# A change to a kernel

A Trainium2 kernel in Tile for eight cores. Each change is traced through the code before it is run; then its result is given, and at the end why.

## The inputs

From the reference program:

~~~python
D_MODEL = 1024
BATCH = 1
SEQ = 256
DEPTH = 2
GRID_W = 64
SSM_WIDTH = D_MODEL
SSM_GROUP = 16
SSM_GROUPS = SSM_WIDTH // SSM_GROUP
SSM_STATE = 64
SSM_DIRS = 2
LOG_STEP_MIN = math.log(1e-3)
LOG_STEP_MAX = math.log(1e-1)
N_HEADS = 16
N_KV_HEADS = 4
HEAD_DIM = D_MODEL // N_HEADS
Q_PER_KV = N_HEADS // N_KV_HEADS
ROPE_AXIS_DIM = HEAD_DIM // 2
ROPE_THETA = 10000.0
ATTN_BLOCK = 128
QKV_WIDTH = (N_HEADS + 2 * N_KV_HEADS) * HEAD_DIM
D_FF = ((8 * D_MODEL // 3 + 127) // 128) * 128
N_EXPERTS = 8
TOP_K = 2
D_FF_EXPERT = 7 * D_MODEL // 2
N_EVEN = (DEPTH + 1) // 2
N_ODD = DEPTH // 2
NORM_EPS = 1e-6
kernel_name = "hybrid_s5_axial_gqa_moe_encoder"
~~~

## The kernel

This version passes the check below. Parts that the changes do not touch are left out, as marked.

~~~python
import math
from contextlib import nullcontext
import numpy as np
import concourse.bass as bass
from concourse import mybir
F32 = mybir.dt.float32
F16 = mybir.dt.float16
BF = mybir.dt.bfloat16
ACT = mybir.ActivationFunctionType
OP = mybir.AluOpType
AX = mybir.AxisListType
ALL = ("core_a", "core_b", "hbm")
GROUPS = [list(range(8))]
EPS = 1e-6
TWO_PI = 6.283184
NS = (96, 104, 112, 120, 128, 136, 144, 152, 160, 176, 192, 224, 256)
def input_shard_spec():
    return {
        "ssm_w_in": (None, None, ALL),
        "ssm_lambda_re": (None, None, ALL, None),
        "ssm_lambda_im": (None, None, ALL, None),
        "ssm_log_step": (None, None, ALL),
        "ssm_b_re": (None, None, ALL, None, None),
        "ssm_b_im": (None, None, ALL, None, None),
        "ssm_c_re": (None, None, ALL, None, None),
        "ssm_c_im": (None, None, ALL, None, None),
        "ssm_d": (None, ALL),
        "ssm_w_glu": (None, None, ALL),
        "ssm_w_out": (None, None, ALL),
        "ffn_w_gate": (None, None, ALL),
        "ffn_w_up": (None, None, ALL),
        "ffn_w_down": (None, None, ALL),
        "attn_w_out": (None, None, ALL),
        "moe_w_gate": (None, ALL, None, None),
        "moe_w_up": (None, ALL, None, None),
        "moe_w_down": (None, ALL, None, None),
    }
def _tables():
    eye = np.eye(128)
    ones = np.ones((128, 128))
    blk = np.kron(np.eye(2), np.ones((64, 64)))
    rot = np.zeros((128, 128))
    for m in range(0, 128, 2):
        rot[m + 1, m] = -1.0
        rot[m, m + 1] = 1.0
    j = np.arange(256)
    t = (j % 32) * 8 + j // 32
    row, col = t // 64, t % 64
    freqs = 10000.0 ** (-np.arange(0, 32, 2, dtype=np.float64) / 32)
    ang = np.concatenate([row[:, None] * freqs, col[:, None] * freqs], axis=1)
    d = (np.arange(128) % 64) // 2
    cosT = np.cos(ang)[:, d].T
    sinT = np.sin(ang)[:, d].T
    mask = np.kron(np.eye(8), np.ones((16, 1)))
    tri = np.triu(np.ones((128, 128)), 1)
    iota = np.tile(np.concatenate([np.arange(256), np.array(NS[:-1]) + 0.5]), (128, 1))
    half = np.concatenate([eye, ones, blk, rot, cosT, sinT, mask, tri, iota], axis=1).astype(np.float16)
    k8 = np.arange(8)
    c32 = np.arange(32)
    fwd_s, bwd_s = 8 - k8, k8 + 1
    fwd_o, bwd_o = k8, 7 - k8
    fa = np.concatenate([fwd_s - 8, fwd_o, [1], 8 * c32])
    ba = np.concatenate([bwd_s - 8, bwd_o, [1], 8 * (31 - c32)])
    fm = np.concatenate([fwd_s, fwd_o, [1]])
    bm = np.concatenate([bwd_s, bwd_o, [1]])
    f = np.concatenate([fa, fm])
    b = np.concatenate([ba, bm])
    expo = np.concatenate([np.tile(f, (64, 1)), np.tile(b, (64, 1))], axis=0)
    full = np.concatenate([eye, expo], axis=1).astype(np.float32)
    return half, full
def kernel(tc, ins, outs):
    nc = tc.nc
    out = outs[0]
    V, S, T, G = nc.vector, nc.scalar, nc.tensor, nc.gpsimd
# ... lines 75 to 77 left out
    pid = nc.sync.partition_id()
    ctx = []
    def pool(name, bufs=1, side="left"):
        cm = tc.sbuf_pool(name=name, bufs=bufs, side=side)
        ctx.append(cm)
        return cm.__enter__()
    base = pool("base")
    cur = [base]
    def tl(shape, dtype, name, p=None, tag=None):
        return (p or cur[0]).tile(shape, dtype, name=name, tag=tag or name)
    def open_pool(name):
        cm = tc.sbuf_pool(name=name, bufs=1, side="right", reuse_waits="tile")
        cur[0] = cm.__enter__()
        return cm
    hs = pool("hs", 2)
    agp = pool("agp", 2)
    ep1 = pool("e1", 3)
    ep1_cm = ctx[-1]
    wp_cm = tc.sbuf_pool(name="weights", bufs=1, side="right")
    wp = wp_cm.__enter__()
    ph1 = open_pool("ph1")
    wm_cm = tc.psum_pool(name="psW", bufs=1)
    wmp = wm_cm.__enter__()
    ps_cm = tc.psum_pool(name="psA", bufs=7)
    psp = ps_cm.__enter__()
    cnt = [0]
    def ps(shape, dtype=F32):
        cnt[0] += 1
        return psp.tile(shape, dtype, name=f"ps{cnt[0]}", tag="bank")
# ... lines 107 to 118 left out
    ident = half[:, 0:128]
    ones = half[:, 128:256]
# ... lines 121 to 125 left out
    tri = half[:, 1032:1160]
    iota = half[:, 1160:1416]
    lims = half[:, 1416:1416 + len(NS) - 1]
# ... lines 129 to 138 left out
    for i, nm in enumerate(("ssm_b_re", "ssm_b_im")):
        for d in range(2):
            nc.sync.dma_start(out=bt[64 * d:64 * d + 64, i], in_=ins[nm][0, d].rearrange("g p s -> p g s"))
    for i, nm in enumerate(("ssm_c_re", "ssm_c_im")):
        nc.sync.dma_start(out=ct[:, i], in_=ins[nm][0].rearrange("d g s p -> (g s) d p"))
    dsk = tl([128, 1], BF, "dsk")
    G.dma_start(out=dsk[:], in_=ins["ssm_d"][0].rearrange("(p o) -> p o", o=1))
# ... lines 146 to 157 left out
    wqkv = tl([128, 8, 320], BF, "wqkv", wp)
    wq_d = ins["attn_w_qkv"][0].rearrange("(k p) n -> p k n", p=128)
    nc.sync.dma_start(out=wqkv[:, :, 0:128], in_=wq_d[:, :, bass.ds(pid * 128, 128)])
    kvh = pid // 2
    for dst in (128, 192):
        nc.sync.dma_start(out=wqkv[:, :, dst:dst + 64], in_=wq_d[:, :, bass.ds(kvh * 64 + 1024, 64)])
    nc.sync.dma_start(out=wqkv[:, :, 256:320], in_=wq_d[:, :, bass.ds(kvh * 64 + 1280, 64)])
    qkg = tl([128, 2], BF, "qkg", wp)
    for i, nm in enumerate(("attn_q_gain", "attn_k_gain")):
        for d in range(2):
            G.dma_start(out=qkg[64 * d:64 * d + 64, i:i + 1], in_=ins[nm][0].rearrange("(p o) -> p o", o=1))
    w_ao = tl([128, 8, 128], BF, "w_ao", wp)
    nc.sync.dma_start(out=w_ao[:], in_=ins["attn_w_out"][0].rearrange("(k p) n -> p k n", p=128))
    w_rt = tl([128, 8, 8], BF, "w_rt", base)
    nc.sync.dma_start(out=w_rt[:], in_=ins["moe_w_router"][0].rearrange("(k p) n -> p k n", p=128))
    experts = []
    def alloc_chunk(c, p):
        wg = p.tile([128, 2, 8, 512], BF, name=f"wg{c}", tag="wg")
        wd = p.tile([128, 4, 1024], BF, name=f"wd{c}", tag="wd")
        experts.append((wg, wd))
    def load_piece(n, after=None):
        c, j = n // 3, n % 3
        wg, wd = experts[c]
        cs = slice(512 * c, 512 * c + 512)
        if j < 2:
            dst = wg[:, j]
            src = ins[("moe_w_gate", "moe_w_up")[j]][0, 0, :, cs]
            first = wg[0:1, j, 0, 0:1]
        else:
            dst = wd[:]
            src = ins["moe_w_down"][0, 0, cs]
            first = wd[0:1, 0, 0:1]
        if after is not None and lead[0] is None:
            V.tensor_copy(first, after)
        with tc.issue_after(lead[0].ins) if lead[0] is not None else nullcontext():
            d = nc.sync.dma_start(out=dst, in_=src.rearrange("(k p) n -> p k n", p=128))
        if after is not None:
            lead[0] = d
    def load_pieces(lo, hi, after):
        lead[0] = None
        for n in range(lo, hi):
            load_piece(n, after)
    lead = [None]
    for c in range(3):
        alloc_chunk(c, ep1)
    for n in range(3):
        load_piece(n)
    S.preload_act_table_set("natural_log_exp_and_others")
    eps = tl([128, 1], F32, "eps", base)
    V.memset(eps[:], EPS)
    identb = tl([128, 128], BF, "identb", base)
    V.tensor_copy(identb[:], ident)
    onesb = tl([128, 128], BF, "onesb", base)
    V.memset(onesb[:], 1.0)
    def gain(l, i):
        o = (l * 4 + i) * 8
        return gT[:, o:o + 8]
    pidv = nc.vector.partition_id()
    def table(name, *after):
        if not after:
            S.preload_act_table_set(name)
            return
        with tc.issue_after(after[-1].ins):
            S.preload_act_table_set(name)
    def rsqrt_mean(dst, src, n, bias=None):
        S.activation(dst, src, ACT.Ln, bias=eps[:] if bias is None else bias, scale=1.0 / n)
        return S.activation(dst, dst, ACT.Exp, scale=-0.5)
    wbank = wmp.tile([128, 512], F32, name="wbank", tag="w")
    def warm(n, after):
        with tc.issue_after(after.ins):
            for _ in range(n):
                T.matmul(wbank[:], lhsT=ident, rhs=half[:, 0:512], start=True, stop=True)
    def spread(r, name, dtype=F16, tag="spread"):
        d = tl([128, 2, 128], dtype, "d" + name, tag=tag + ("b" if dtype == BF else ""))
        for t in range(2):
            V.tensor_scalar(d[:, t], ident, r[:, t:t + 1], None, OP.mult)
        return d
    def bcast(r, name, permute=False):
        d = spread(r, name)
        p = ps([128, 256])
        T.matmul(p[:], lhsT=ones, rhs=d[:].rearrange("p t c -> p (t c)"), start=True, stop=True)
        o = tl([128, 256], F16, "o" + name)
        if permute:
            S.copy(o[:].rearrange("p (t c) -> p t c", t=8), p[:].rearrange("p (c t) -> p t c", t=8))
        else:
            S.copy(o[:], p[:])
        return o
    def allgather(mine, name, width=256):
        every = agp.tile([128, 8, width], F16, name=name, tag="ag")
        with tc.collective(replica_groups=GROUPS, shared_outs=[every[:]], sems=1) as cc:
            (recv,) = cc.sems
            inc = cc.remote_dma_broadcast_einops(every[:], mine, remote_sem=recv, repeat="R p f -> S p R f")
            cc.wait_inc(recv, inc, acquire=[every[:]])
        return every
    NST = 4
    def prepare_send(hT, name):
        hown = tl([128, 256], F16, "hown" + name, tag="hown")
        V.tensor_copy(hown[:].unsqueeze(1), hT[:, bass.ds(pidv, 1), :])
        sq = tl([128, NST, 256], BF, "sq" + name, tag="sqs")
        V.tensor_tensor(sq[:, 3], hown[:], hown[:], OP.mult)
        return hown, sq
    def send(pm, l, i, prep, name):
        hown, sq = prep
        g = gown[:, l * 4 + i:l * 4 + i + 1]
        pay = tl([128, 256], F16, "pay" + name, tag="pay")
        V.tensor_scalar(pay[:], pm, g, None, OP.mult)
        S.activation(sq[:, 0], pm, ACT.Square)
        V.tensor_tensor(sq[:, 1], pay[:], hown[:], OP.mult)
        V.tensor_tensor(sq[:, 2], pay[:], pay[:], OP.mult)
        pst_ = ps([128, NST, 2])
        for j in (3, 1, 2, 0):
            for t in range(2):
                st_i = T.matmul(pst_[:, j, t:t + 1], lhsT=sq[:, j, 128 * t:128 * t + 128], rhs=onesb[:, 0:1], start=True, stop=True)
        warm(7, st_i)
        stv = pst_[:].rearrange("p a b -> p (a b)")
        pb = tl([128, 4 * NST], F16, "pstat" + name, tag="pstat")
        hl = pb[:].bitcast(BF)
        V.tensor_copy(hl[:, 0:2 * NST], stv)
        V.tensor_tensor(hl[:, 2 * NST:], stv, hl[:, 0:2 * NST], OP.subtract)
        every = agp.tile([128, 8, 256], F16, name="ag" + name, tag="ag")
        stats = tl([128, 8, 4 * NST], F16, "sg" + name, base)
        with tc.collective(replica_groups=GROUPS, shared_outs=[every[:], stats[:]], sems=2) as cc:
            s0, s1 = cc.sems
            i0 = cc.remote_dma_broadcast_einops(every[:], pay[:], remote_sem=s0, repeat="R p f -> S p R f")
            i1 = cc.remote_dma_broadcast_einops(stats[:], pb[:], remote_sem=s1, repeat="R p f -> S p R f")
            cc.wait_inc(s0, i0, acquire=[every[:]])
            cc.wait_inc(s1, i1, acquire=[stats[:]])
        return every, stats
    def receive(evs, hT, name):
        ev, stats = evs
        st = tl([128, NST, 2], F32, "st" + name, tag="st_")
        V.tensor_reduce(st[:].rearrange("p a b -> p (a b)"), stats[:].bitcast(BF).rearrange("p r (h q) -> p q r h", h=2), AX.XY, OP.add)
        r1 = tl([128, 2], F32, "r1" + name, tag="r1_")
        rsqrt_mean(r1[:], st[:, 0], 1024)
        rB = bcast(r1, "rB" + name)
        hn = hs.tile([128, 8, 256], F16, name="h" + name, tag="h")
        tmp = tl([128, 8, 256], F16, "tmp" + name, tag="tmp")
        for eng, a, b in ((V, 0, 2), (G, 6, 8), (V, 2, 4), (V, 4, 6)):
            eng.tensor_tensor(tmp[:, a:b], ev[:, a:b, 0:256], rB[:].unsqueeze(1).to_broadcast([128, b - a, 256]), OP.mult)
            eng.tensor_tensor(hn[:, a:b], tmp[:, a:b], hT[:, a:b], OP.add)
        a_ = tl([128, 2], F32, "a" + name, tag="a_")
        V.tensor_tensor(a_[:], st[:, 2], r1[:], OP.mult)
        V.scalar_tensor_tensor(a_[:], st[:, 1], 2.0, a_[:], OP.mult, OP.add)
        V.tensor_tensor(a_[:], a_[:], r1[:], OP.mult)
        ms = tl([128, 2], F32, "ms" + name, tag="ms_")
        V.tensor_tensor(ms[:], a_[:], st[:, 3], OP.add)
        r2 = tl([128, 2], F32, "r2" + name, base)
        r2_i = rsqrt_mean(r2[:], ms[:], 1024)
        return hn, ms, r2, r2_i
    ssx = tl([128, 2], F32, "ssx")
    junk = tl([128, 1024], BF, "junk")
    xT = hs.tile([128, 8, 256], F16, name="xT", tag="h")
# ... lines 310 to 332 left out
    LR, LI, LRS, W = (prm[:, i, :] for i in range(4))
# ... lines 334 to 339 left out
    MAGIC = 12582912.0
# ... lines 341 to 343 left out
    table("trig_and_small", mag_i)
    def turns(dst, lo, n, name):
        a = tl([128, 2, 8, n], F32, "an" + name)
        V.tensor_tensor(a[:, 0], wr[:].unsqueeze(2).to_broadcast([128, 8, n]),
                        expA[:, lo:lo + n].unsqueeze(1).to_broadcast([128, 8, n]), OP.mult)
        V.tensor_scalar(a[:, 1], a[:, 0], 0.25, None, OP.add)
        r = tl([128, 2, 8, n], F32, "rn" + name)
        V.tensor_scalar(r[:], a[:], MAGIC, MAGIC, OP.add, OP.subtract)
        V.tensor_tensor(a[:], a[:], r[:], OP.subtract)
        return S.activation(dst, a[:], ACT.Sin, scale=TWO_PI)
# ... lines 354 to 359 left out
    pwx = tl([128, 2, 2, 8, 8, 16], F16, "pwx")
    def expand(m):
        for i in (1, 0):
            r = S.copy(pwx[:, m, i], pw[:, i, :, 8 * m:8 * m + 8].unsqueeze(3).to_broadcast([128, 8, 8, 16]))
        return r
# ... lines 365 to 422 left out
    V.transpose(ut[:].rearrange("p a t s -> p t a s"), u16[:].rearrange("p (t a s) -> p t a s", t=8, a=2))
    def mul(e, m, i, src, j, name):
        t = tl([128, 8, 8, 16], F16, name)
        for g in (0, 4):
            e.tensor_tensor(t[:, g:g + 4], pwx[:, m, i, g:g + 4], src[:, j, g:g + 4].unsqueeze(2).to_broadcast([128, 4, 8, 16]), OP.mult)
        return t
# ... lines 429 to 442 left out
        for hf in range(2):
# ... lines 444 to 511 left out
    py = ps([128, 256])
# ... lines 513 to 524 left out
        T.matmul(o, lhsT=pcs[:, 0, g, :], rhs=ore[:, g], start=True, stop=False, tile_position=pos)
        T.matmul(o, lhsT=psn[:, 1, g, :], rhs=ore[:, g], start=False, stop=False, tile_position=pos)
        T.matmul(o, lhsT=psn[:, 0, g, :], rhs=noim[:, g], start=False, stop=False, tile_position=pos)
# ... lines 528 to 544 left out
    wrf = w_rt[:].bitcast(F16)
# ... lines 546 to 552 left out
    th = tl([128, 256], F16, "th")
    th_i = S.activation(th[:], pg[:], ACT.Tanh, scale=0.5)
    g2 = tl([128, 256], F16, "g2")
    V.scalar_tensor_tensor(g2[:], th[:], 1.0, gh[:], OP.add, OP.mult)
    table("natural_log_exp_and_others", th_i)
    gB = allgather(g2[:], "agB")
    pm = ps([128, 256])
# ... lines 560 to 562 left out
    ph1.__exit__(None, None, None)
    ph2 = open_pool("ph2")
    h1, _, r1, r1_i = receive(mx, xT, "1")
    load_pieces(3, 5, h1[0:1, 0, 0:1])
    table("silu_and_others", r1_i)
    actE = tl([128, 3, 8, 256], F16, "actE")
    afs = []
    for m in range(3):
        mw = 128 if m < 2 else 96
        pg2 = ps([128, 2, 256])
        for j in range(2):
            for k in range(8):
                T.matmul(pg2[0:mw, j], lhsT=wguf[:, k, j, 128 * m:128 * m + mw], rhs=h1[:, k, :], start=k == 0, stop=k == 7)
        if m == 0:
            r1 = bcast(r1, "rF")
            with tc.issue_after(r1_i.ins):
                for k in range(8):
                    S.activation(wqf[:, k], wqkv[:, k], ACT.Copy, scale=gain(1, 0)[:, k:k + 1])
                V.tensor_tensor(wrf, w_rt[:], gain(1, 2).unsqueeze(2).to_broadcast([128, 8, 8]), OP.mult)
            prep2 = prepare_send(h1, "2")
        gu = tl([128, 2, 256], F32, f"gu{m % 2}")
        V.tensor_tensor(gu[0:mw], pg2[0:mw], r1[0:mw].unsqueeze(1).to_broadcast([mw, 2, 256]), OP.mult)
        sl = tl([128, 256], F16, f"sl{m % 2}")
        sl_i = S.activation(sl[0:mw], gu[0:mw, 0], ACT.Silu)
        af = tl([128, 256], F16, f"af{m}")
        if mw < 128:
            V.memset(af[96:128], 0.0)
        V.tensor_tensor(af[0:mw], sl[0:mw], gu[0:mw, 1], OP.mult)
        afs.append(af)
    with tc.collective(replica_groups=GROUPS, shared_outs=[actE[:, m] for m in range(3)], sems=3) as cc:
        incs = [cc.remote_dma_broadcast_einops(actE[:, m], afs[m][:], remote_sem=cc.sems[m], repeat="R p f -> S p R f") for m in range(3)]
# ... lines 594 to 596 left out
    for m in range(3):
        mw = 128 if m < 2 else 96
        for s in range(8):
            T.matmul(pf[:], lhsT=wdn[0:mw, s, m, :], rhs=actE[0:mw, m, s, :], start=m == 0 and s == 0, stop=m == 2 and s == 7)
    table("natural_log_exp_and_others", sl_i)
    fx = send(pf[:], 0, 3, prep2, "2")
    h2, ms2, r2, _ = receive(fx, h1, "2")
    load_pieces(5, 9, h2[0:1, 0, 0:1])
    prep3 = prepare_send(h2, "3")
    e2 = tl([128, 2], F32, "e2t")
    V.tensor_scalar(e2[:], ms2[:], 64 * EPS / 1024, 64 * EPS * EPS, OP.mult, OP.add)
    de = spread(e2, "de", BF)
    qkgf = tl([128, 2], F32, "qkgf")
# ... lines 610 to 645 left out
    scale = 1.0 / 8.0
# ... lines 647 to 653 left out
        psc = ps([128, 2, 256])
# ... lines 655 to 679 left out
    o16 = tl([128, 256], F16, "o16")
    S.copy(o16[:], po[:])
    oA = allgather(o16[:], "agE")
    pa = ps([128, 256])
    for k in range(8):
        T.matmul(pa[:], lhsT=w_ao[:, k, :], rhs=oA[:, k, :], start=k == 0, stop=k == 7)
    ax = send(pa[:], 1, 1, prep3, "3")
    h3, _, r3, _ = receive(ax, h2, "3")
    ph2.__exit__(None, None, None)
    wp_cm.__exit__(None, None, None)
    ep3 = tc.sbuf_pool(name="e3", bufs=4, side="left", reuse_waits="tile")
    ctx.append(ep3)
    ep3p = ep3.__enter__()
    for c in range(3, 7):
        alloc_chunk(c, ep3p)
    ph3 = open_pool("ph3")
    hnat = agp.tile([128, 2, 1024], F16, name="hnat", tag="ag")
    plg = ps([128, 2, 8])
    for t in range(2):
        for k in range(8):
            T.matmul(plg[:, t], lhsT=h3[:, k, 128 * t:128 * t + 128], rhs=wrf[:, k, :], start=k == 0, stop=k == 7)
    for t in range(2):
        p = ps([128, 1024], F16)
        for k in range(8):
            T.transpose(p[:, 128 * k:128 * k + 128], h3[:, k, 128 * t:128 * t + 128], ident)
        S.copy(hnat[:, t], p[:])
    gow = tl([128, 2], F32, "gownr")
    lg = tl([128, 2, 8], F32, "lg")
    top = tl([128, 2, 8], F32, "top")
    nm = tl([128, 2], F32, "nm")
    ee = tl([128, 2, 8], F32, "ee")
    em = tl([128, 2, 8], F32, "em")
    se = tl([128, 2], F32, "se")
    V.tensor_tensor(lg[:], plg[:], r3[:].unsqueeze(2).to_broadcast([128, 2, 8]), OP.mult)
    for t in range(2):
        V.max(top[:, t], lg[:, t])
    mk = tl([128, 2, 8], F32, "mk")
    V.tensor_tensor(mk[:], lg[:], top[:, :, 1:2].to_broadcast([128, 2, 8]), OP.is_ge)
    mown = tl([128, 2], F16, "mown")
    V.tensor_copy(mown[:].unsqueeze(2), mk[:, :, bass.ds(pidv, 1)])
    prk = ps([128, 3])
    T.matmul(prk[:, 0:1], lhsT=tri, rhs=mown[:, 0:1], start=True, stop=True)
    T.matmul(prk[:, 1:2], lhsT=ones, rhs=mown[:, 0:1], start=True, stop=False)
    T.matmul(prk[:, 1:2], lhsT=tri, rhs=mown[:, 1:2], start=False, stop=True)
    T.matmul(prk[:, 2:3], lhsT=ones, rhs=mown[:, 0:1], start=True, stop=False)
    T.matmul(prk[:, 2:3], lhsT=ones, rhs=mown[:, 1:2], start=False, stop=True)
    rk = tl([128, 3], F32, "rk")
    V.tensor_copy(rk[:], prk[:])
    mr = tl([128, 2], F32, "mr")
    V.tensor_tensor(mr[:], mown[:], r3[:], OP.mult)
    vi = tl([1, len(NS) - 1], F32, "vi")
    vs = tl([1, 1], F32, "vs")
    V.scalar_tensor_tensor(vi[:], lims[0:1], rk[0:1, 2:3], ones[0:1, 0:len(NS) - 1], OP.is_lt, OP.mult, accum_out=vs[:])
    vx = tl([1, 1], mybir.dt.int32, "vx")
    V.tensor_copy(vx[:], vs[:])
    sel = tl([128, 2, 256], F16, "sel")
    for t in range(2):
        V.tensor_scalar(sel[:, t], iota, rk[:, t:t + 1], mr[:, t:t + 1], OP.is_equal, OP.mult)
    hg = tl([128, 8, 256], F16, "hg")
    for kp in range(4):
        pgt = ps([128, 2, 256])
        for i in range(2):
            k = 2 * kp + i
            for t in range(2):
                T.matmul(pgt[:, i], lhsT=hnat[:, t, 128 * k:128 * k + 128], rhs=sel[:, t], start=t == 0, stop=t == 1)
            if kp % 2:
                S.activation(hg[:, k], pgt[:, i], ACT.Copy, scale=gain(1, 2)[:, k:k + 1])
            else:
                V.tensor_scalar(hg[:, k], pgt[:, i], gain(1, 2)[:, k:k + 1], None, OP.mult)
    V.tensor_scalar(nm[:], top[:, :, 0], -1.0, None, OP.mult)
    for t in range(2):
        ee_i = S.activation(ee[:, t], lg[:, t], ACT.Exp, bias=nm[:, t:t + 1])
    V.tensor_tensor(em[:], mk[:], ee[:], OP.mult)
    V.tensor_reduce(se[:], em[:], AX.X, OP.add)
    V.reciprocal(se[:], se[:])
    V.tensor_tensor(gow[:].unsqueeze(2), em[:, :, bass.ds(pidv, 1)], se[:].unsqueeze(2), OP.mult)
    gsel = tl([128, 2, 256], F16, "gsel", tag="sel")
    for t in range(2):
        V.tensor_scalar(gsel[:, t], iota, rk[:, t:t + 1], gow[:, t:t + 1], OP.is_equal, OP.mult)
    gT_ = tl([128, 2, 256], F16, "gTs")
    mo = hs.tile([128, 8, 8, 32], F16, name="mo", tag="h")
    table("silu_and_others", ee_i)
    load_pieces(9, 21, h3[0:1, 0, 0:1])
    engs = [mybir.EngineType.PE, mybir.EngineType.Activation, mybir.EngineType.DVE, mybir.EngineType.SP]
    vreg = {}
    for en, h in zip(engs, (nc.tensor, nc.scalar, nc.vector, nc.sync)):
        vreg[en] = h.value_load(vx[0:1, 0:1], min_val=0, max_val=len(NS) - 1)
    ps_cm.__exit__(None, None, None)
    wm_cm.__exit__(None, None, None)
    acc_cm = tc.psum_pool(name="psAcc", bufs=1)
    accp = acc_cm.__enter__()
    gu_cm = tc.psum_pool(name="psGU", bufs=4)
    gup = gu_cm.__enter__()
    ap_cm = tc.sbuf_pool(name="act", bufs=2, side="right")
    apool = ap_cm.__enter__()
    for arm in tc.Switch(vreg, len(NS)):
        N = NS[arm]
        acc = [accp.tile([128, 2, 256], F32, name=f"acc{i}_{N}", tag=f"acc{i}") for i in range(4)]
        def gate_up(c):
            wg, wd = experts[c]
            at = apool.tile([128, 4, 256], F16, name=f"at{c}_{N}", tag="at")
            for j in range(4):
                pgu = gup.tile([128, 2, 256], F32, name=f"gu{c}_{j}_{N}", tag="gu")
                for i in range(2):
                    for k in range(8):
                        T.matmul(pgu[:, i, 0:N], lhsT=wg[:, i, k, 128 * j:128 * j + 128], rhs=hg[:, k, 0:N], start=k == 0, stop=k == 7)
                st = apool.tile([128, 256], F16, name=f"st{c}_{j}_{N}", tag="st")
                st_i = S.activation(st[:, 0:N], pgu[:, 0, 0:N], ACT.Silu)
                V.tensor_tensor(at[:, j, 0:N], st[:, 0:N], pgu[:, 1, 0:N], OP.mult)
            if c == 6:
                table("natural_log_exp_and_others", st_i)
            if c == 0:
                p = gup.tile([128, 2, 256], F16, name=f"pgs_{N}", tag="gu")
                for st in range(2):
                    for t in range(2):
                        T.transpose(p[:, st, 128 * t:128 * t + 128], gsel[:, t, 128 * st:128 * st + 128], ident)
                V.tensor_copy(gT_[:], p[:])
            return at
        def down(c, at):
            wg, wd = experts[c]
            for dm in range(8):
                for j in range(4):
                    T.matmul(acc[dm // 2][:, dm % 2, 0:N], lhsT=wd[:, j, 128 * dm:128 * dm + 128], rhs=at[:, j, 0:N],
                             start=c == 0 and j == 0 and dm % 2 == 0, stop=c == 6 and j == 3 and dm % 2 == 1, skip_group_check=True)
        with tc.manual_schedule(engines={mybir.EngineType.PE}):
            prev = None
            for c in range(7):
                at = gate_up(c)
                if prev is not None:
                    down(c - 1, prev)
                prev = at
            wd = experts[6][1]
            nst = (N + 127) // 128
            yT = agp.tile([128, 8, 256], F16, name=f"yT_{N}", tag="ag")
            yn = apool.tile([128, 2, 1024], F16, name=f"yn_{N}", tag="yn", bufs=1)
            ws = [128] * nst
            lo = 128 * nst
            if N < lo:
                V.memset(yT[:, :, N:lo], 0.0)
            def fin_down(i):
                for dm in (2 * i, 2 * i + 1):
                    for j in range(4):
                        T.matmul(acc[i][:, dm % 2, 0:N], lhsT=wd[:, j, 128 * dm:128 * dm + 128], rhs=prev[:, j, 0:N],
                                 start=False, stop=j == 3 and dm % 2 == 1, skip_group_check=True)
                (V.tensor_copy if i % 2 else S.copy)(yT[:, 2 * i:2 * i + 2, 0:N], acc[i][:, :, 0:N])
            def fin_turn(i):
                for st, w in enumerate(ws):
                    p = gup.tile([128, 2, 128], F16, name=f"pyn{i}_{st}_{N}", tag="gu")
                    for j in range(2):
                        T.transpose(p[0:w, j], yT[:, 2 * i + j, 128 * st:128 * st + w], ident)
                    (S.copy if (i + st) % 2 else V.tensor_copy)(yn[0:w, st, 256 * i:256 * i + 256], p[0:w].rearrange("p a b -> p (a b)"))
            def fin_scatter(i):
                p = gup.tile([128, 2, 256], F32, name=f"psc{i}_{N}", tag="gu")
                for j in range(2):
                    k = 2 * i + j
                    for st, w in enumerate(ws):
                        T.matmul(p[:, j], lhsT=yn[0:w, st, 128 * k:128 * k + 128], rhs=gT_[0:w, st], start=st == 0, stop=st == nst - 1)
                src = p[:].rearrange("p k (s c) -> p s k c", s=8)
                (V.tensor_copy if i % 2 else S.copy)(mo[:, :, 2 * i:2 * i + 2, :], src)
            fin_down(0)
            fin_down(1)
            fin_turn(0)
            fin_down(2)
            fin_turn(1)
            fin_scatter(0)
            fin_down(3)
            fin_turn(2)
            fin_scatter(1)
            fin_turn(3)
            fin_scatter(2)
            fin_scatter(3)
    gu_cm.__exit__(None, None, None)
    acc_cm.__exit__(None, None, None)
    psp = None
    fin_cm = tc.psum_pool(name="psF", bufs=1)
    finp = fin_cm.__enter__()
    rs = agp.tile([128, 8, 256], F16, name="rs", tag="ag")
    with tc.collective(replica_groups=GROUPS, shared_outs=[rs[:]], sems=1) as cc:
        (recv,) = cc.sems
        inc = cc.remote_dma_broadcast_einops(rs[:], mo[:].rearrange("p s k c -> p s (k c)"), remote_sem=recv, rearrange="R p S f -> S p R f")
        cc.wait_inc(recv, inc, acquire=[rs[:]])
    ap_cm.__exit__(None, None, None)
# ... lines 862 to 865 left out
    pr_ = finp.tile([128, 256], F32, name="prs", tag="prs")
    for r in range(8):
        T.matmul(pr_[:], lhsT=ident, rhs=rs[:, r, :], start=r == 0, stop=r == 7)
    fsq = tl([128, 8, 32], BF, "fsq")
    S.activation(fsq[:].rearrange("p k c -> p (k c)"), pr_[:], ACT.Square)
    pn_ = finp.tile([128, 32], F32, name="pnf", tag="pnf")
    for k in range(8):
        T.matmul(pn_[:], lhsT=onesb[:], rhs=fsq[:, k, :], start=k == 0, stop=k == 7)
    rf = tl([128, 32], F32, "rf")
    rsqrt_mean(rf[:], pn_[:], 1024)
    h3s = tl([128, 8, 32], F16, "h3s")
    V.tensor_copy(h3s[:], h3[:, :, bass.ds(pidv * 32, 32)])
    prg = tl([128, 8, 32], F32, "prg")
    V.tensor_tensor(prg[:], pr_[:].rearrange("p (k c) -> p k c", k=8), gain(1, 3).unsqueeze(2).to_broadcast([128, 8, 32]), OP.mult)
    f1 = tl([128, 8, 32], F32, "f1")
    V.tensor_tensor(f1[:], prg[:], rf[:].unsqueeze(1).to_broadcast([128, 8, 32]), OP.mult)
    f2 = tl([128, 8, 32], F16, "f2")
    V.tensor_tensor(f2[:], f1[:], h3s[:], OP.add)
    po_ = [finp.tile([32, 4, 128], F16, name=f"pof{i}", tag=f"pof{i}") for i in range(2)]
    fo = tl([32, 1024], BF, "fo")
    for i in range(2):
        for k in range(4):
            T.transpose(po_[i][:, k, :], f2[:, 4 * i + k, :], ident)
        (V.tensor_copy if i else S.copy)(fo[:, 512 * i:512 * i + 512], po_[i][:].rearrange("p k n -> p (k n)"))
    fin = tl([32, 8, 1024], BF, "fin")
# ... lines 891 to 901 left out
~~~

## The check

Each version is built for the chip and then run in the instruction-level simulator with its race detector on. The run must end, and the outputs must be finite and agree with the reference within bounds. A version can fail by a data race, a semaphore race, a deadlock, NaN or inf, wrong values, a read of memory that it has not written, or a refusal by the build. The simulator fills memory that was never written with NaN and refuses most reads of bytes that still belong to an earlier tile. Tile gives a tile its slot at its first write; tiles of one tag take their slots in the order in which the code first writes them, while other ready work may be reordered; a deadlock over slots is found when the kernel is built. The race detector takes semaphore waits and drains, with what follows from them, as order. Queue order serves between TensorE's matmuls and transposes, except in the row-tile case below; on another engine it does not order a compute instruction's write after an earlier compute instruction's read, whatever the distance. It also counts as data races, when nothing orders them, two engines on one PSUM bank and 32-partition quadrant, reads included; two matmuls from different row tiles of one tiling mode into one bank and quadrant; and two Pool instructions in which different Q7 cores both read or both write the same 16 partitions, the cores being counted from each operand's start partition. A wait on an engine's compute instruction covers its earlier compute instructions. Most reads of SBUF or PSUM bytes last written under another tensor's name are refused, padding included.

## Change 1, to the kernel above

~~~diff
--- before.py
+++ after.py
@@ -13,7 +13,9 @@
 GROUPS = [list(range(8))]
 EPS = 1e-6
 TWO_PI = 6.283184
-NS = (96, 104, 112, 120, 128, 136, 144, 152, 160, 176, 192, 224, 256)
+NS = (32, 40, 48, 56, 64, 72, 80, 88, 96, 104, 112, 120, 128, 136, 144, 152, 160, 176, 192, 224, 256)
+EG = 2
+E_AX, F_AX = {2: (("core_a", "core_b"), "hbm"), 4: ("core_a", ("core_b", "hbm"))}[EG]
 def input_shard_spec():
     return {
         "ssm_w_in": (None, None, ALL),
@@ -31,9 +33,9 @@
         "ffn_w_up": (None, None, ALL),
         "ffn_w_down": (None, None, ALL),
         "attn_w_out": (None, None, ALL),
-        "moe_w_gate": (None, ALL, None, None),
-        "moe_w_up": (None, ALL, None, None),
-        "moe_w_down": (None, ALL, None, None),
+        "moe_w_gate": (None, E_AX, None, F_AX),
+        "moe_w_up": (None, E_AX, None, F_AX),
+        "moe_w_down": (None, E_AX, F_AX, None),
     }
 def _tables():
     eye = np.eye(128)
@@ -91,7 +93,7 @@
         return cm
     hs = pool("hs", 2)
     agp = pool("agp", 2)
-    ep1 = pool("e1", 3)
+    ep1 = pool("e1", 5)
     ep1_cm = ctx[-1]
     wp_cm = tc.sbuf_pool(name="weights", bufs=1, side="right")
     wp = wp_cm.__enter__()
@@ -168,40 +170,45 @@
             G.dma_start(out=qkg[64 * d:64 * d + 64, i:i + 1], in_=ins[nm][0].rearrange("(p o) -> p o", o=1))
     w_ao = tl([128, 8, 128], BF, "w_ao", wp)
     nc.sync.dma_start(out=w_ao[:], in_=ins["attn_w_out"][0].rearrange("(k p) n -> p k n", p=128))
-    w_rt = tl([128, 8, 8], BF, "w_rt", base)
-    nc.sync.dma_start(out=w_rt[:], in_=ins["moe_w_router"][0].rearrange("(k p) n -> p k n", p=128))
-    experts = []
-    def alloc_chunk(c, p):
-        wg = p.tile([128, 2, 8, 512], BF, name=f"wg{c}", tag="wg")
-        wd = p.tile([128, 4, 1024], BF, name=f"wd{c}", tag="wd")
-        experts.append((wg, wd))
-    def load_piece(n, after=None):
-        c, j = n // 3, n % 3
-        wg, wd = experts[c]
-        cs = slice(512 * c, 512 * c + 512)
+    w_rt = tl([128, 8, 8 + EG], BF, "w_rt", base)
+    wr_d = ins["moe_w_router"][0].rearrange("(k p) n -> p k n", p=128)
+    nc.sync.dma_start(out=w_rt[:, :, 0:8], in_=wr_d)
+    nc.sync.dma_start(out=w_rt[:, :, 8:8 + EG], in_=wr_d[:, :, bass.ds((pid // EG) * EG, EG)])
+    pieces = []
+    def alloc_pieces(n, p):
+        for _ in range(n):
+            c = len(pieces)
+            pieces.append(p.tile([128, 7168], BF, name=f"wx{c}", tag="wx"))
+    def piece(n):
+        if n % 3 < 2:
+            return pieces[n][:].rearrange("p (k f) -> p k f", k=8)
+        return pieces[n][:].rearrange("p (j n) -> p j n", j=7)
+    def load_half(n, after=None):
+        c, hf = n // 2, n % 2
+        u, j = c // 3, c % 3
+        e, part = u * EG // 4, u % (4 // EG)
+        fs = 896 * part
         if j < 2:
-            dst = wg[:, j]
-            src = ins[("moe_w_gate", "moe_w_up")[j]][0, 0, :, cs]
-            first = wg[0:1, j, 0, 0:1]
+            src = ins[("moe_w_gate", "moe_w_up")[j]][0, e, 512 * hf:512 * hf + 512, fs:fs + 896]
+            dst = piece(c)[:, 4 * hf:4 * hf + 4]
         else:
-            dst = wd[:]
-            src = ins["moe_w_down"][0, 0, cs]
-            first = wd[0:1, 0, 0:1]
+            lo, hi = ((0, 4), (4, 7))[hf]
+            src = ins["moe_w_down"][0, e, fs + 128 * lo:fs + 128 * hi]
+            dst = piece(c)[:, lo:hi]
         if after is not None and lead[0] is None:
-            V.tensor_copy(first, after)
+            V.tensor_copy(dst[0:1, 0, 0:1], after)
         with tc.issue_after(lead[0].ins) if lead[0] is not None else nullcontext():
             d = nc.sync.dma_start(out=dst, in_=src.rearrange("(k p) n -> p k n", p=128))
         if after is not None:
             lead[0] = d
-    def load_pieces(lo, hi, after):
+    def load_halves(lo, hi, after):
         lead[0] = None
         for n in range(lo, hi):
-            load_piece(n, after)
+            load_half(n, after)
     lead = [None]
-    for c in range(3):
-        alloc_chunk(c, ep1)
+    alloc_pieces(5, ep1)
     for n in range(3):
-        load_piece(n)
+        load_half(n)
     S.preload_act_table_set("natural_log_exp_and_others")
     eps = tl([128, 1], F32, "eps", base)
     V.memset(eps[:], EPS)
@@ -563,7 +570,7 @@
     ph1.__exit__(None, None, None)
     ph2 = open_pool("ph2")
     h1, _, r1, r1_i = receive(mx, xT, "1")
-    load_pieces(3, 5, h1[0:1, 0, 0:1])
+    load_halves(3, 5, h1[0:1, 0, 0:1])
     table("silu_and_others", r1_i)
     actE = tl([128, 3, 8, 256], F16, "actE")
     afs = []
@@ -578,7 +585,7 @@
             with tc.issue_after(r1_i.ins):
                 for k in range(8):
                     S.activation(wqf[:, k], wqkv[:, k], ACT.Copy, scale=gain(1, 0)[:, k:k + 1])
-                V.tensor_tensor(wrf, w_rt[:], gain(1, 2).unsqueeze(2).to_broadcast([128, 8, 8]), OP.mult)
+                V.tensor_tensor(wrf, w_rt[:], gain(1, 2).unsqueeze(2).to_broadcast([128, 8, 8 + EG]), OP.mult)
             prep2 = prepare_send(h1, "2")
         gu = tl([128, 2, 256], F32, f"gu{m % 2}")
         V.tensor_tensor(gu[0:mw], pg2[0:mw], r1[0:mw].unsqueeze(1).to_broadcast([mw, 2, 256]), OP.mult)
@@ -601,7 +608,7 @@
     table("natural_log_exp_and_others", sl_i)
     fx = send(pf[:], 0, 3, prep2, "2")
     h2, ms2, r2, _ = receive(fx, h1, "2")
-    load_pieces(5, 9, h2[0:1, 0, 0:1])
+    load_halves(5, 10, h2[0:1, 0, 0:1])
     prep3 = prepare_send(h2, "3")
     e2 = tl([128, 2], F32, "e2t")
     V.tensor_scalar(e2[:], ms2[:], 64 * EPS / 1024, 64 * EPS * EPS, OP.mult, OP.add)
@@ -687,14 +694,13 @@
     h3, _, r3, _ = receive(ax, h2, "3")
     ph2.__exit__(None, None, None)
     wp_cm.__exit__(None, None, None)
-    ep3 = tc.sbuf_pool(name="e3", bufs=4, side="left", reuse_waits="tile")
+    ep3 = tc.sbuf_pool(name="e3", bufs=7, side="left", reuse_waits="tile")
     ctx.append(ep3)
     ep3p = ep3.__enter__()
-    for c in range(3, 7):
-        alloc_chunk(c, ep3p)
+    alloc_pieces(7, ep3p)
     ph3 = open_pool("ph3")
     hnat = agp.tile([128, 2, 1024], F16, name="hnat", tag="ag")
-    plg = ps([128, 2, 8])
+    plg = ps([128, 2, 8 + EG])
     for t in range(2):
         for k in range(8):
             T.matmul(plg[:, t], lhsT=h3[:, k, 128 * t:128 * t + 128], rhs=wrf[:, k, :], start=k == 0, stop=k == 7)
@@ -703,67 +709,61 @@
         for k in range(8):
             T.transpose(p[:, 128 * k:128 * k + 128], h3[:, k, 128 * t:128 * t + 128], ident)
         S.copy(hnat[:, t], p[:])
-    gow = tl([128, 2], F32, "gownr")
-    lg = tl([128, 2, 8], F32, "lg")
+    lg = tl([128, 2, 8 + EG], F32, "lg")
     top = tl([128, 2, 8], F32, "top")
-    nm = tl([128, 2], F32, "nm")
-    ee = tl([128, 2, 8], F32, "ee")
-    em = tl([128, 2, 8], F32, "em")
+    V.tensor_tensor(lg[:], plg[:], r3[:].unsqueeze(2).to_broadcast([128, 2, 8 + EG]), OP.mult)
+    for t in range(2):
+        V.max(top[:, t], lg[:, t, 0:8])
+    mown = tl([128, 2, EG], F16, "mown")
+    V.tensor_tensor(mown[:], lg[:, :, 8:], top[:, :, 1:2].to_broadcast([128, 2, EG]), OP.is_ge)
+    prk = ps([128, 3, EG])
+    T.matmul(prk[:, 0], lhsT=tri, rhs=mown[:, 0], start=True, stop=True)
+    T.matmul(prk[:, 1], lhsT=ones, rhs=mown[:, 0], start=True, stop=False)
+    T.matmul(prk[:, 1], lhsT=tri, rhs=mown[:, 1], start=False, stop=True)
+    T.matmul(prk[:, 2], lhsT=ones, rhs=mown[:, 0], start=True, stop=False)
+    T.matmul(prk[:, 2], lhsT=ones, rhs=mown[:, 1], start=False, stop=True)
+    rk = tl([128, 3, EG], F32, "rk")
+    V.tensor_copy(rk[:], prk[:])
+    mr = tl([128, 2, EG], F32, "mr")
+    V.tensor_tensor(mr[:], mown[:], r3[:].unsqueeze(2).to_broadcast([128, 2, EG]), OP.mult)
+    vi = tl([1, len(NS) - 1], F32, "vi")
+    vs = tl([1, EG], F32, "vs")
+    vx = tl([1, EG], mybir.dt.int32, "vx")
+    for i in range(EG):
+        V.scalar_tensor_tensor(vi[:], lims[0:1], rk[0:1, 2, i:i + 1], ones[0:1, 0:len(NS) - 1], OP.is_lt, OP.mult, accum_out=vs[:, i:i + 1])
+    V.tensor_copy(vx[:], vs[:])
+    sel = [tl([128, 2, 256], F16, f"sel{i}") for i in range(EG)]
+    gsel = [tl([128, 2, 256], F16, f"gsel{i}") for i in range(EG)]
+    gT_ = [tl([128, 2, 256], F16, f"gTs{i}") for i in range(EG)]
+    for t in range(2):
+        V.tensor_scalar(sel[0][:, t], iota, rk[:, t, 0:1], mr[:, t, 0:1], OP.is_equal, OP.mult)
+    dl = tl([128, 2, EG + 1], F32, "dl")
+    V.tensor_tensor(dl[:, :, 0:EG], lg[:, :, 8:], top[:, :, 0:1].to_broadcast([128, 2, EG]), OP.subtract)
+    V.tensor_tensor(dl[:, :, EG:], top[:, :, 1:2], top[:, :, 0:1], OP.subtract)
+    ee = tl([128, 2, EG + 1], F32, "ee")
+    ee_i = S.activation(ee[:], dl[:], ACT.Exp)
+    table("silu_and_others", ee_i)
     se = tl([128, 2], F32, "se")
-    V.tensor_tensor(lg[:], plg[:], r3[:].unsqueeze(2).to_broadcast([128, 2, 8]), OP.mult)
-    for t in range(2):
-        V.max(top[:, t], lg[:, t])
-    mk = tl([128, 2, 8], F32, "mk")
-    V.tensor_tensor(mk[:], lg[:], top[:, :, 1:2].to_broadcast([128, 2, 8]), OP.is_ge)
-    mown = tl([128, 2], F16, "mown")
-    V.tensor_copy(mown[:].unsqueeze(2), mk[:, :, bass.ds(pidv, 1)])
-    prk = ps([128, 3])
-    T.matmul(prk[:, 0:1], lhsT=tri, rhs=mown[:, 0:1], start=True, stop=True)
-    T.matmul(prk[:, 1:2], lhsT=ones, rhs=mown[:, 0:1], start=True, stop=False)
-    T.matmul(prk[:, 1:2], lhsT=tri, rhs=mown[:, 1:2], start=False, stop=True)
-    T.matmul(prk[:, 2:3], lhsT=ones, rhs=mown[:, 0:1], start=True, stop=False)
-    T.matmul(prk[:, 2:3], lhsT=ones, rhs=mown[:, 1:2], start=False, stop=True)
-    rk = tl([128, 3], F32, "rk")
-    V.tensor_copy(rk[:], prk[:])
-    mr = tl([128, 2], F32, "mr")
-    V.tensor_tensor(mr[:], mown[:], r3[:], OP.mult)
-    vi = tl([1, len(NS) - 1], F32, "vi")
-    vs = tl([1, 1], F32, "vs")
-    V.scalar_tensor_tensor(vi[:], lims[0:1], rk[0:1, 2:3], ones[0:1, 0:len(NS) - 1], OP.is_lt, OP.mult, accum_out=vs[:])
-    vx = tl([1, 1], mybir.dt.int32, "vx")
-    V.tensor_copy(vx[:], vs[:])
-    sel = tl([128, 2, 256], F16, "sel")
-    for t in range(2):
-        V.tensor_scalar(sel[:, t], iota, rk[:, t:t + 1], mr[:, t:t + 1], OP.is_equal, OP.mult)
-    hg = tl([128, 8, 256], F16, "hg")
-    for kp in range(4):
-        pgt = ps([128, 2, 256])
-        for i in range(2):
-            k = 2 * kp + i
-            for t in range(2):
-                T.matmul(pgt[:, i], lhsT=hnat[:, t, 128 * k:128 * k + 128], rhs=sel[:, t], start=t == 0, stop=t == 1)
-            if kp % 2:
-                S.activation(hg[:, k], pgt[:, i], ACT.Copy, scale=gain(1, 2)[:, k:k + 1])
-            else:
-                V.tensor_scalar(hg[:, k], pgt[:, i], gain(1, 2)[:, k:k + 1], None, OP.mult)
-    V.tensor_scalar(nm[:], top[:, :, 0], -1.0, None, OP.mult)
-    for t in range(2):
-        ee_i = S.activation(ee[:, t], lg[:, t], ACT.Exp, bias=nm[:, t:t + 1])
-    V.tensor_tensor(em[:], mk[:], ee[:], OP.mult)
-    V.tensor_reduce(se[:], em[:], AX.X, OP.add)
+    V.tensor_scalar(se[:].unsqueeze(2), ee[:, :, EG:], 1.0, None, OP.add)
     V.reciprocal(se[:], se[:])
-    V.tensor_tensor(gow[:].unsqueeze(2), em[:, :, bass.ds(pidv, 1)], se[:].unsqueeze(2), OP.mult)
-    gsel = tl([128, 2, 256], F16, "gsel", tag="sel")
-    for t in range(2):
-        V.tensor_scalar(gsel[:, t], iota, rk[:, t:t + 1], gow[:, t:t + 1], OP.is_equal, OP.mult)
-    gT_ = tl([128, 2, 256], F16, "gTs")
+    gow = tl([128, 2, EG], F32, "gow")
+    V.tensor_tensor(gow[:], ee[:, :, 0:EG], mown[:], OP.mult)
+    V.tensor_tensor(gow[:], gow[:], se[:].unsqueeze(2).to_broadcast([128, 2, EG]), OP.mult)
+    for i in range(1, EG):
+        for t in range(2):
+            G.tensor_scalar(sel[i][:, t], iota, rk[:, t, i:i + 1], mr[:, t, i:i + 1], OP.is_equal, OP.mult)
+    for i in range(EG):
+        for t in range(2):
+            G.tensor_scalar(gsel[i][:, t], iota, rk[:, t, i:i + 1], gow[:, t, i:i + 1], OP.is_equal, OP.mult)
+    h3s = tl([128, 8, 32], F16, "h3s")
+    V.tensor_copy(h3s[:], h3[:, :, bass.ds(pidv * 32, 32)])
     mo = hs.tile([128, 8, 8, 32], F16, name="mo", tag="h")
-    table("silu_and_others", ee_i)
-    load_pieces(9, 21, h3[0:1, 0, 0:1])
+    load_halves(10, 24, h3[0:1, 0, 0:1])
     engs = [mybir.EngineType.PE, mybir.EngineType.Activation, mybir.EngineType.DVE, mybir.EngineType.SP]
-    vreg = {}
-    for en, h in zip(engs, (nc.tensor, nc.scalar, nc.vector, nc.sync)):
-        vreg[en] = h.value_load(vx[0:1, 0:1], min_val=0, max_val=len(NS) - 1)
+    vreg = []
+    for i in range(EG):
+        vreg.append({en: h.value_load(vx[0:1, i:i + 1], min_val=0, max_val=len(NS) - 1)
+                     for en, h in zip(engs, (nc.tensor, nc.scalar, nc.vector, nc.sync))})
     ps_cm.__exit__(None, None, None)
     wm_cm.__exit__(None, None, None)
     acc_cm = tc.psum_pool(name="psAcc", bufs=1)
@@ -772,82 +772,128 @@
     gup = gu_cm.__enter__()
     ap_cm = tc.sbuf_pool(name="act", bufs=2, side="right")
     apool = ap_cm.__enter__()
-    for arm in tc.Switch(vreg, len(NS)):
+    yTs = []
+    for i in range(EG - 1):
+        yTs.append(agp.tile([128, 8, 256], F16, name=f"yT{i}", tag="ag"))
+        G.memset(yTs[i][:], 0.0)
+    yn = hs.tile([128, 2, 1024], F16, name="yn", tag="h")
+    hgs = [apool.tile([128, 8, 256], F16, name="hg", tag="hg", bufs=1)] * EG
+    def run_expert(e, arm):
         N = NS[arm]
-        acc = [accp.tile([128, 2, 256], F32, name=f"acc{i}_{N}", tag=f"acc{i}") for i in range(4)]
-        def gate_up(c):
-            wg, wd = experts[c]
-            at = apool.tile([128, 4, 256], F16, name=f"at{c}_{N}", tag="at")
-            for j in range(4):
-                pgu = gup.tile([128, 2, 256], F32, name=f"gu{c}_{j}_{N}", tag="gu")
+        lab = f"{e}_{N}"
+        last = e == EG - 1
+        hg = hgs[e]
+        acc = [accp.tile([128, 2, 256], F32, name=f"acc{i}_{lab}", tag=f"acc{i}") for i in range(4)]
+        blocks = [(u, js) for u in range(4) if u * EG // 4 == e for js in (range(0, 4), range(4, 7))]
+        def gather():
+            for kp in range(4):
+                pgt = gup.tile([128, 2, 256], F32, name=f"gt{kp}_{lab}", tag="gu")
+                for i in range(2):
+                    k = 2 * kp + i
+                    for t in range(2):
+                        T.matmul(pgt[:, i, 0:N], lhsT=hnat[:, t, 128 * k:128 * k + 128], rhs=sel[e][:, t, 0:N], start=t == 0, stop=t == 1)
+                    if kp % 2:
+                        S.activation(hg[:, k, 0:N], pgt[:, i, 0:N], ACT.Copy, scale=gain(1, 2)[:, k:k + 1])
+                    else:
+                        V.tensor_scalar(hg[:, k, 0:N], pgt[:, i, 0:N], gain(1, 2)[:, k:k + 1], None, OP.mult)
+        def gate_up(b):
+            u, js = blocks[b]
+            at = apool.tile([128, 4, 256], F16, name=f"at{b}_{lab}", tag="at")
+            for x, j in enumerate(js):
+                pgu = gup.tile([128, 2, 256], F32, name=f"gu{b}_{j}_{lab}", tag="gu")
                 for i in range(2):
                     for k in range(8):
-                        T.matmul(pgu[:, i, 0:N], lhsT=wg[:, i, k, 128 * j:128 * j + 128], rhs=hg[:, k, 0:N], start=k == 0, stop=k == 7)
-                st = apool.tile([128, 256], F16, name=f"st{c}_{j}_{N}", tag="st")
+                        T.matmul(pgu[:, i, 0:N], lhsT=piece(3 * u + i)[:, k, 128 * j:128 * j + 128], rhs=hg[:, k, 0:N], start=k == 0, stop=k == 7)
+                st = apool.tile([128, 256], F16, name=f"st{b}_{j}_{lab}", tag="st")
                 st_i = S.activation(st[:, 0:N], pgu[:, 0, 0:N], ACT.Silu)
-                V.tensor_tensor(at[:, j, 0:N], st[:, 0:N], pgu[:, 1, 0:N], OP.mult)
-            if c == 6:
+                V.tensor_tensor(at[:, x, 0:N], st[:, 0:N], pgu[:, 1, 0:N], OP.mult)
+            if last and b == len(blocks) - 1:
                 table("natural_log_exp_and_others", st_i)
-            if c == 0:
-                p = gup.tile([128, 2, 256], F16, name=f"pgs_{N}", tag="gu")
-                for st in range(2):
-                    for t in range(2):
-                        T.transpose(p[:, st, 128 * t:128 * t + 128], gsel[:, t, 128 * st:128 * st + 128], ident)
-                V.tensor_copy(gT_[:], p[:])
             return at
-        def down(c, at):
-            wg, wd = experts[c]
-            for dm in range(8):
-                for j in range(4):
-                    T.matmul(acc[dm // 2][:, dm % 2, 0:N], lhsT=wd[:, j, 128 * dm:128 * dm + 128], rhs=at[:, j, 0:N],
-                             start=c == 0 and j == 0 and dm % 2 == 0, stop=c == 6 and j == 3 and dm % 2 == 1, skip_group_check=True)
+        def gates(i):
+            p = gup.tile([128, 2, 256], F16, name=f"pgs{i}_{lab}", tag="gu")
+            for st in range(2):
+                for t in range(2):
+                    T.transpose(p[:, st, 128 * t:128 * t + 128], gsel[i][:, t, 128 * st:128 * st + 128], ident)
+            V.tensor_copy(gT_[i][:], p[:])
+        def down_pair(b, at, i, final):
+            u, js = blocks[b]
+            for dm in (2 * i, 2 * i + 1):
+                for x, j in enumerate(js):
+                    T.matmul(acc[i][:, dm % 2, 0:N], lhsT=piece(3 * u + 2)[:, j, 128 * dm:128 * dm + 128], rhs=at[:, x, 0:N],
+                             start=b == 0 and x == 0 and dm % 2 == 0, stop=final and x == len(js) - 1 and dm % 2 == 1, skip_group_check=True)
+        def turn(x, i, yT, yn, n):
+            for st in range(n):
+                p = gup.tile([128, 2, 128], F16, name=f"pyn{x}_{i}_{st}_{lab}", tag="gu")
+                for j in range(2):
+                    T.transpose(p[:, j], yT[:, 2 * i + j, 128 * st:128 * st + 128], ident)
+                (S.copy if (i + st) % 2 else V.tensor_copy)(yn[:, st, 256 * i:256 * i + 256], p[:].rearrange("p a b -> p (a b)"))
+        def scatter(x, i, yn, n):
+            p = gup.tile([128, 2, 256], F32, name=f"psc{x}_{i}_{lab}", tag="gu")
+            mp = mo[:, :, 2 * i:2 * i + 2, :]
+            for j in range(2):
+                k = 2 * i + j
+                pre = x > 0 and i % 2 == 0
+                if pre:
+                    T.matmul(p[:, j].rearrange("p (s c) -> p s c", s=8), lhsT=ident, rhs=mo[:, :, k, :], start=True, stop=False)
+                for st in range(n):
+                    T.matmul(p[:, j], lhsT=yn[:, st, 128 * k:128 * k + 128], rhs=gT_[x][:, st], start=st == 0 and not pre, stop=st == n - 1)
+            src = p[:].rearrange("p k (s c) -> p s k c", s=8)
+            if i % 2 == 0:
+                S.copy(mp, src)
+            elif x == 0:
+                V.tensor_copy(mp, src)
+            else:
+                V.tensor_tensor(mp, src, mp, OP.add)
         with tc.manual_schedule(engines={mybir.EngineType.PE}):
+            gather()
+            if e:
+                for i in range(4):
+                    turn(e - 1, i, yTs[e - 1], yn, 2)
             prev = None
-            for c in range(7):
-                at = gate_up(c)
+            for b in range(len(blocks)):
+                at = gate_up(b)
+                if b == 0:
+                    if e:
+                        for i in range(4):
+                            scatter(e - 1, i, yn, 2)
+                    else:
+                        for i in range(EG):
+                            gates(i)
                 if prev is not None:
-                    down(c - 1, prev)
+                    for i in range(4):
+                        down_pair(b - 1, prev, i, False)
                 prev = at
-            wd = experts[6][1]
-            nst = (N + 127) // 128
-            yT = agp.tile([128, 8, 256], F16, name=f"yT_{N}", tag="ag")
-            yn = apool.tile([128, 2, 1024], F16, name=f"yn_{N}", tag="yn", bufs=1)
-            ws = [128] * nst
-            lo = 128 * nst
-            if N < lo:
-                V.memset(yT[:, :, N:lo], 0.0)
+            b = len(blocks) - 1
+            if last:
+                yT = agp.tile([128, 8, 256], F16, name=f"yT_{lab}", tag="ag")
+                nst = (N + 127) // 128
+                if N < 128 * nst:
+                    V.memset(yT[:, :, N:128 * nst], 0.0)
+            else:
+                yT = yTs[e]
             def fin_down(i):
-                for dm in (2 * i, 2 * i + 1):
-                    for j in range(4):
-                        T.matmul(acc[i][:, dm % 2, 0:N], lhsT=wd[:, j, 128 * dm:128 * dm + 128], rhs=prev[:, j, 0:N],
-                                 start=False, stop=j == 3 and dm % 2 == 1, skip_group_check=True)
+                down_pair(b, prev, i, True)
                 (V.tensor_copy if i % 2 else S.copy)(yT[:, 2 * i:2 * i + 2, 0:N], acc[i][:, :, 0:N])
-            def fin_turn(i):
-                for st, w in enumerate(ws):
-                    p = gup.tile([128, 2, 128], F16, name=f"pyn{i}_{st}_{N}", tag="gu")
-                    for j in range(2):
-                        T.transpose(p[0:w, j], yT[:, 2 * i + j, 128 * st:128 * st + w], ident)
-                    (S.copy if (i + st) % 2 else V.tensor_copy)(yn[0:w, st, 256 * i:256 * i + 256], p[0:w].rearrange("p a b -> p (a b)"))
-            def fin_scatter(i):
-                p = gup.tile([128, 2, 256], F32, name=f"psc{i}_{N}", tag="gu")
-                for j in range(2):
-                    k = 2 * i + j
-                    for st, w in enumerate(ws):
-                        T.matmul(p[:, j], lhsT=yn[0:w, st, 128 * k:128 * k + 128], rhs=gT_[0:w, st], start=st == 0, stop=st == nst - 1)
-                src = p[:].rearrange("p k (s c) -> p s k c", s=8)
-                (V.tensor_copy if i % 2 else S.copy)(mo[:, :, 2 * i:2 * i + 2, :], src)
-            fin_down(0)
-            fin_down(1)
-            fin_turn(0)
-            fin_down(2)
-            fin_turn(1)
-            fin_scatter(0)
-            fin_down(3)
-            fin_turn(2)
-            fin_scatter(1)
-            fin_turn(3)
-            fin_scatter(2)
-            fin_scatter(3)
+            if not last:
+                for i in range(4):
+                    fin_down(i)
+            else:
+                fin_down(0)
+                fin_down(1)
+                turn(e, 0, yT, yn, nst)
+                fin_down(2)
+                turn(e, 1, yT, yn, nst)
+                scatter(e, 0, yn, nst)
+                fin_down(3)
+                turn(e, 2, yT, yn, nst)
+                scatter(e, 1, yn, nst)
+                turn(e, 3, yT, yn, nst)
+                scatter(e, 2, yn, nst)
+                scatter(e, 3, yn, nst)
+    for e in range(EG):
+        for arm in tc.Switch(vreg[e], len(NS)):
+            run_expert(e, arm)
     gu_cm.__exit__(None, None, None)
     acc_cm.__exit__(None, None, None)
     psp = None
@@ -873,8 +919,6 @@
         T.matmul(pn_[:], lhsT=onesb[:], rhs=fsq[:, k, :], start=k == 0, stop=k == 7)
     rf = tl([128, 32], F32, "rf")
     rsqrt_mean(rf[:], pn_[:], 1024)
-    h3s = tl([128, 8, 32], F16, "h3s")
-    V.tensor_copy(h3s[:], h3[:, :, bass.ds(pidv * 32, 32)])
     prg = tl([128, 8, 32], F32, "prg")
     V.tensor_tensor(prg[:], pr_[:].rearrange("p (k c) -> p k c", k=8), gain(1, 3).unsqueeze(2).to_broadcast([128, 8, 32]), OP.mult)
     f1 = tl([128, 8, 32], F32, "f1")
~~~

### Trace

1. Hunks in order.
   - `NS` grows to 21 arms; `EG = 2`; the MoE weights are sharded by expert pair and by half of F.
   - `ep1` has 5 bufs of tag "wx", `ep3` has 7.
   - `w_rt` becomes [128, 8, 10]; `load_half` issues 24 half pieces.
   - The `wrf` broadcast is widened.
   - `plg`, `lg`, `mown`, `prk`, `rk`, `mr`, `vs`, `vx` gain an expert axis; `gow` comes from `dl`/`ee`.
   - `sel`, `gsel`, `gT_` are doubled, partly on Pool; the `h3s` copy moves ahead of the Switches.
   - `yTs[0]` takes tag "ag" and `yn` takes tag "h"; `hg` is in `apool`.
   - Two Switches run `run_expert`; `gather`, which reads `hnat`, now sits inside the arms.
   - The old `h3s` lines are removed.

2. Sharding and pieces. The local gate shape is [1, 2, 1024, 1792]. For n=0: c=0, u=0, e=0, part=0, rows 0:512, columns 0:896, destination `piece(0)[:, 0:4]`. For n=11: c=5, u=1, j=2, part=1, hf=1, so down rows 896+512 to 896+896 go to blocks 4:7. For n=23: c=11, u=3, e=1, fs=896. `wr_d[:, :, bass.ds((pid // EG) * EG, EG)]` picks experts 2·(pid//2) and the next, the pair owned by a core whose last axis is hbm. The closing sum over eight cores adds the two F halves. These indices are consistent.

3. Weight space. Each piece is 7168·2 = 14336 bytes; 12 pieces make 172032. Before, 7 chunks of 24576 also made 172032. `e1` shrinks from 73728 to 71680 and `e3` grows from 98304 to 100352. In `ph3`, two each of `sel`, `gsel`, `gT_` take 6144 bytes, against `sel`/`gsel` shared 1024, `gT_` 1024 and `hg` 4096. In `apool`, `hg` of 4096 replaces `yn` of 4096. The growth left over, with `h3s` now in `ph3`, is hundreds of bytes, so space likely gives no refusal.

4. Router. Can the duplicate columns disagree with `top`? Columns 8 and 9 multiply the same weights by the same activations, and `top` is the max over `lg[:, t, 0:8]`, so `is_ge` against `top[:, :, 1:2]` marks the top two. With two chosen, the denominator is 1 + exp(top1 − top0), which is `ee[:, :, EG:]` plus 1.0. `dl` is never positive, so no overflow. `gow` is masked by `mown`.

5. `prk[:, 1]` and `prk[:, 2]` share a bank; each `start=True` clears the whole bank's bits over the quadrants, as the Trainium skill's PSUM page states. Group 1 is finished before group 2 starts, and TensorE completes matmuls in order, so no open sum is lost. In `down_pair`, only even dm at b=0, x=0 starts; odd dm finds clear bits and overwrites.

6. `scatter` with `pre`: identity × `mo` starts, then `yn` matmuls accumulate with the same flat layout (s·32+c). For j=1 the start clears bits of j=0, whose group is complete. Odd i adds with `V.tensor_tensor(mp, src, mp, OP.add)`, one PSUM input. Legal.

7. Unwritten bytes. `yTs[0]` is zeroed by `G.memset(yTs[i][:], 0.0)` in SBUF, which Pool may write, before columns 0:N are filled, so `turn(0, …, 2)` reads written data. In the last expert at N=32, nst=1 and columns 32:128 get `V.memset`. `hg` is written and read over 0:N. Both `gT_` tiles are filled by `gates` in expert 0. No NaN source.

8. Tag "h", 2 slots: `h2`, `h3`, then `yn` and `mo`. `yn` is first written by `turn(0)` in expert 1's arm, `mo` by `scatter(0)` after it. Does `h3` still have a reader in or after the arms? Its printed reads are `plg`, the transposes, `load_halves(10, 24, h3[...])` and `h3s`, now placed before the Switches. So both slots are free by then. Lines 862 to 865 are left out and are not used here.

9. Tag "ag", 2 slots. Printed order: `agE`, `ag3`, `hnat`, `yT0`, then `yT_1_N` per arm, then `rs`. `hnat` is first written after `oA` is dead, and `yT0` by the memset after `ag3` is dead in `receive`. From there `hnat` and `yT0` hold both slots.

10. When do those two end? In expert 1, `gather()` reads `hnat` in every one of 21 arms (`lhsT=hnat[:, t, ...]`), and `turn(e - 1, i, yTs[e - 1], yn, 2)` reads `yT0` in every one of 21 arms. In the first arm, N=32, the code reaches `yT = agp.tile(..., name=f"yT_{lab}", tag="ag")` and writes `V.memset(yT[:, :, 32:128], 0.0)`, which needs a slot.

11. Could `hnat` be freed after this arm's gather? A tile's release depends on all its accessors, and further reads of `hnat` stand in arms 1 to 20, instructions of later blocks. The same holds for `yT0`. A block is scheduled as a unit, so the write in arm 0 cannot be postponed behind arms 1 to 20. It waits for a release that waits for arms scheduled after it.

12. Did the old code meet this? No: `hg` was gathered before the Switch, so `hnat` had no reader inside an arm, and `yT_N` was arm-local; `ag3` was dead too. Both slots were free on entry. The gather's move into the arms and the second long-lived tile `yT0` remove both.

13. Other tags in the arms: `acc0`–`acc3`, "gu" (4), "at", "st" hold arm-local tiles, each read in its own arm. `gather` uses four "gu" tiles drained by ScalarE and VectorE. `hg` is one tile, used under one name by both experts, ordered by Tile's tracking. No further cycle there.

14. Pool additions: `G.tensor_scalar` reads `iota`, `rk`, `mr`, `gow` in SBUF, all written by VectorE under the same names; no PSUM operand. Each writes its own rows over 128 partitions, so the Q7 cores keep to their own partitions.

15. Weighing. Indices, routing, accumulation and initial values hold. The slot count of tag "ag" does not: three tiles are live in expert 1's arms over two slots, with two of them read in all later arms. This is met at build, on any schedule. What could save it is only a release of an outer tile inside each arm, which no printed line shows. The forecast is a slot deadlock found by the build.

Verdict before the run: it deadlocks (chance of passing: 20 in 100).

### Result

The version deadlocked.

~~~text
concourse.bass_interp.DeadlockException: Deadlock detected!
Tile yT_1_32_11159 (needed by I-11160, InstMemset from kernel.py::872) is waiting for a slot of tag 'ag' of pool 'agp' (bufs=2); all of that tag's slots are held by hnat_1115, yT0_1303.
If the tiles on a line above must be live at the same time, raise bufs= for their tag or give some of them another tag.
Core 0, ins I-11176, InstMatmult from kernel.py::829 deadlocked waiting for instruction I-11160, InstMemset from kernel.py::872 to complete in instruction I-11176
Core 0, ins I-11176, InstMatmult from kernel.py::829 deadlocked waiting for instruction I-11167, InstTensorCopy from kernel.py::877 to complete in instruction I-11176
Core 0, ins I-11177, InstMatmult from kernel.py::829 deadlocked waiting for instruction I-11160, InstMemset from kernel.py::872 to complete in instruction I-11177
Core 0, ins I-11177, InstMatmult from kernel.py::829 deadlocked waiting for instruction I-11167, InstTensorCopy from kernel.py::877 to complete in instruction I-11177
Core 0, ins I-11177, InstMatmult from kernel.py::829 deadlocked waiting for instruction I-11176, InstMatmult from kernel.py::829 to start in instruction I-11177
Core 0, ins I-11178, InstTensorCopy from kernel.py::830 deadlocked waiting for instruction I-11177, InstMatmult from kernel.py::829 to complete in instruction I-11178
Core 0, ins I-11178, InstTensorCopy from kernel.py::830 deadlocked waiting for instruction I-11176, InstMatmult from kernel.py::829 to complete in instruction I-11178
Core 0, ins I-11179, InstMatmult from kernel.py::823 deadlocked waiting for instruction I-11177, InstMatmult from kernel.py::829 to start in instruction I-11179
Core 0, ins I-11180, InstMatmult from kernel.py::823 deadlocked waiting for instruction I-11179, InstMatmult from kernel.py::823 to start in instruction I-11180
Core 0, ins I-11181, InstMatmult from kernel.py::823 deadlocked waiting f
~~~

## Trying a fix

Steps 9 to 12 found it: memset I-11160 needs a slot for yT_1_32 while hnat_1115 and yT0_1303 hold both of agp's. The cut message adds only followers. A repair must drop one live tile; yT0, already turned within each expert-1 arm, can be rewritten without new space.

~~~diff
--- before.py
+++ after.py
@@ -867,5 +867,5 @@
             b = len(blocks) - 1
             if last:
-                yT = agp.tile([128, 8, 256], F16, name=f"yT_{lab}", tag="ag")
+                yT = yTs[e - 1]
                 nst = (N + 127) // 128
                 if N < 128 * nst:
~~~

Tag "ag" then holds only hnat and yT0 inside the arms, two tiles over two slots, and both end before rs. The memset and fin_down writes follow the eight turn reads per arm, an order Tile tracks; stale columns past 128 * nst stay unread. No bytes are added. Remaining risks are a fault behind the deadlock, such as h3s moved ahead of left-out lines 862 to 865, or a late reader of h3 under tag "h". Chance of passing: 77 in 100.

The patched version passed the check.

The run bears out that a shared `yT0` ends the deadlock, so the patch cures the fault; the patched version was not run on a chip. "A repair must drop one live tile" is false: the message itself offers a higher `bufs=` or another tag. Either costs 4096 bytes per partition, the other tag only if it is given `bufs=1`; neither was run, and the printed code does not show whether SBUF has that room. "Eight turn reads" is false too: the four calls make sixteen transposes. Given up is any overlap of `yT`'s first writes with those transposes.

## Why change 1 failed

The deciding rule is Tile's: a tile's release depends on all its accessors, so a tile read in every arm of a Switch keeps its slot through the last arm, and a first write inside an earlier arm cannot wait for it.

In the passing kernel the hidden states were gathered before the Switch and no `yT0` existed. No outer tile of tag "ag" had a reader inside the arms, so each arm's `yT_{N}` found a slot.

On a chip. The build stops while the instructions are being ordered, so no program exists and nothing reaches a chip.

The trace in hindsight. The forecast was right, and steps 10 and 11 decided it.

Step 14 is unsupported in part: it says `iota`, `rk`, `mr`, `gow` are "all written by VectorE". `iota` is the slice `half[:, 1160:1416]`, and the lines that fill `half` are left out; only the other three have printed VectorE writers.

Step 2 assumed how `pid` maps to the shard axes; the printed code does not show it. The patched version, which keeps the sharding, space, routing, `pre` accumulation and tag "h" use, settles those doubts for the check.

To carry over. When a change moves a read of an outer tile into Switch arms, or adds a long-lived tile to a tag, count that tag's live tiles at each first write inside an arm. An outer tile keeps its slot at least until the last arm that reads it, even if only one later arm does.
